# A change to a kernel

A Trainium2 kernel in Tile. Each change is traced through the code before it is run; then its result is given, and at the end why.

## The inputs

From the reference program:

~~~python
D_MODEL = 1024
BATCH = 1
SEQ = 256
DEPTH = 2
DEC_BATCH = 1
DEC_SEQ = 32
PAST_LEN = 128
CHUNK = 64
Q_BLOCK = 128
D_PLE = 256
FOX_HEADS = 8
FOX_HEAD_DIM = 64
FOX_W = FOX_HEADS * FOX_HEAD_DIM
MLA_HEADS = 8
MLA_Q_RANK = 256
MLA_KV_RANK = 128
MLA_NOPE = 64
MLA_ROPE = 32
MLA_V = 64
MLA_W = MLA_HEADS * MLA_V
ROPE_THETA = 10000.0
D_FF = 2816
N_EXPERTS = 8
TOP_K = 2
D_FF_EXPERT = 2816
N_DENSE = (DEPTH + 1) // 2
N_MOE = DEPTH // 2
DN_ALPHA = (2 * DEPTH) ** 0.25
DN_BETA = (8 * DEPTH) ** -0.25
LN_EPS = 1e-5
RMS_EPS = 1e-6
NEG_INF = -1e30
IN_SIZES = (FOX_W, FOX_W, FOX_W, FOX_HEADS, MLA_Q_RANK, MLA_KV_RANK, MLA_ROPE, D_MODEL, D_MODEL)
IN_WIDTH = 3 * FOX_W + FOX_HEADS + MLA_Q_RANK + MLA_KV_RANK + MLA_ROPE + 2 * D_MODEL
kernel_name = 'hybrid_fox_mla_streaming_step'
~~~

The reference program's inputs, by name, type and shape:

~~~text
x_prompt: float32 [1, 256, 1024]
x_sample: float32 [1, 32, 1024]
cache_fox_k: float32 [2, 1, 128, 8, 64]
cache_fox_v: float32 [2, 1, 128, 8, 64]
cache_fox_logf: float32 [2, 1, 128, 8]
cache_mla_ckv: float32 [2, 1, 128, 128]
cache_mla_krope: float32 [2, 1, 128, 32]
p_prompt: float32 [2, 1, 256, 256]
p_sample: float32 [2, 1, 32, 256]
w_in: float32 [2, 1024, 4008]
b_fox_f: float32 [2, 8]
g_mla_cq: float32 [2, 256]
w_mla_qb: float32 [2, 256, 768]
g_mla_ckv: float32 [2, 128]
w_mla_kvb: float32 [2, 128, 1024]
w_o_fox: float32 [2, 512, 1024]
w_o_mla: float32 [2, 512, 1024]
w_out: float32 [2, 1024, 1024]
ln_mix_g: float32 [2, 1024]
ln_mix_b: float32 [2, 1024]
w_ffn_gate: float32 [1, 1024, 2816]
w_ffn_up: float32 [1, 1024, 2816]
w_ffn_down: float32 [1, 2816, 1024]
w_router: float32 [1, 1024, 8]
b_router: float32 [1, 8]
w_moe_gate: float32 [1, 8, 1024, 2816]
w_moe_up: float32 [1, 8, 1024, 2816]
w_moe_down: float32 [1, 8, 2816, 1024]
w_ple_proj: float32 [2, 256, 1024]
w_ple_gate: float32 [2, 1024, 1024]
ln_ffn_g: float32 [2, 1024]
ln_ffn_b: float32 [2, 1024]
~~~

## The kernel

This version passes the check below. Parts that the changes do not touch are left out, as marked.

~~~python
from contextlib import ExitStack
import numpy as np
import concourse.bass as bass
import concourse.tile as tile
from concourse import mybir
F32 = mybir.dt.float32
F32R = mybir.dt.float32r
I32 = mybir.dt.int32
BF16 = mybir.dt.bfloat16
AF = mybir.ActivationFunctionType
ALU = mybir.AluOpType
AX = mybir.AxisListType
ENG = mybir.EngineType
PSUM = bass.MemoryType.PSUM
P = 128
T = 288
TP = 256
TS = 32
PAST = 128
NK = T + PAST
D = 1024
KD = D // P
H = 8
HD = 64
FF = 2816
KF = FF // P
NE = 8
DEPTH = 2
ALPHA = (2 * DEPTH) ** 0.25
LN_EPS = 1e-5
RMS_EPS = 1e-6
NEG = -1e30
MLA_SCALE = 96 ** -0.5
CB = 8
PC = 832
GB = FF // 256
NCH = 2 * GB + KF // 2
NVEC = 36
QOFF, KOFF, VOFF, FOFF, CQOFF, CKVOFF, KROFF, GAOFF, GBOFF = (
    0, 512, 1024, 1536, 1544, 1800, 1928, 1960, 2984)
def plan():
    tiles, where = [], {}
    def lin(key, name, idx, kc, cols):
        for m, segs in enumerate(cols):
            where[key, m] = len(tiles)
            for k in range(kc):
                tiles.append((name, idx, k * P, segs))
    def runs(off, n):
        return [[(off + m * P, P)] for m in range(n)]
    for l in range(DEPTH):
# ... lines 51 to 60 left out
        for m in range(8):
            where[(l, "oa"), m] = len(tiles)
            tiles += [("w_o_fox", l, k * P, [(m * P, P)]) for k in range(4)]
            where[(l, "ob"), m] = len(tiles)
            tiles += [("w_o_mla", l, k * P, [(m * P, P)]) for k in range(4)]
        lin((l, "out"), "w_out", l, KD, runs(0, 8))
        lin((l, "pp"), "w_ple_proj", l, 2, runs(0, 8))
        lin((l, "pg"), "w_ple_gate", l, KD, runs(0, 8))
        if l % 2 == 0:
            for m in range(KF):
                where[(l, "fg"), m] = len(tiles)
                tiles += [("w_ffn_gate", l // 2, k * P, [(m * P, P)]) for k in range(KD)]
                where[(l, "fu"), m] = len(tiles)
                tiles += [("w_ffn_up", l // 2, k * P, [(m * P, P)]) for k in range(KD)]
            lin((l, "fd"), "w_ffn_down", l // 2, KF, runs(0, 8))
    while len(tiles) % CB:
        tiles.append(None)
    return tiles, where
TILES, WHERE = plan()
def pack(inp):
    f = np.float32
    a = {k: np.asarray(v) for k, v in inp.items()}
    n = len(TILES)
    ws = np.zeros((n // CB, P, CB, P), f)
    for t, d in enumerate(TILES):
        if d is None:
# ... lines 87 to 89 left out
        for off, w in segs:
            if off is not None:
                ws[t // CB, :, t % CB, c:c + w] = a[name][idx, k0:k0 + P, off:off + w]
            c += w
    gu = np.stack([a["w_moe_gate"][0].reshape(NE, 2, 4, P, GB, 256),
# ... lines 95 to 98 left out
    def fm(x):
        return np.ascontiguousarray(x.T.reshape(-1, P, x.shape[0]).transpose(1, 0, 2))
# ... lines 101 to 123 left out
    return {
        "ws": ws.reshape(n // CB, P, CB * P),
        "we": we,
        "xT": fm(x),
# ... lines 128 to 142 left out
OUTS = {"y": (T, D), "ok": (DEPTH, HD, H, T), "ov": (DEPTH, T, 512), "olf": (DEPTH, H, T),
        "ock": (DEPTH, P, T), "okr": (DEPTH, 32, T)}
def unpack(r):
    y, ok, ov = r["y"], r["ok"], r["ov"].reshape(DEPTH, T, H, HD)
    ok = ok.transpose(0, 3, 2, 1)
    lf, ck, kr = (r[n].transpose(0, 2, 1) for n in ("olf", "ock", "okr"))
    def cut(z, s):
        return np.ascontiguousarray(z[:, None, s])
    out = [np.ascontiguousarray(y[None, :TP]), np.ascontiguousarray(y[None, TP:])]
    for s in (slice(0, TP), slice(TP, T)):
        out += [cut(z, s) for z in (ok, ov, lf, ck, kr)]
    return tuple(out)
class Net:
    def __init__(self, ctx, tc, i, o):
        self.ctx, self.tc, self.nc, self.i, self.o = ctx, tc, tc.nc, i, o
        self.flip = 0
        self.chunks = {}
    def pool(self, name, bufs=1, stack=None, **kw):
        if "space" not in kw:
            kw.setdefault("reuse_waits", "tile")
        return (stack or self.ctx).enter_context(self.tc.tile_pool(name=name, bufs=bufs, **kw))
    def weight(self, t, cut=CB * P):
        n, j = divmod(t, CB)
        if n not in self.chunks:
            nc = self.nc
            raw = self.wpool.tile([P, CB * P], F32, tag="raw", bufs=3, name="raw")
            nc.sync.dma_start(raw, self.i["ws"][n])
            wh = self.wpool.tile([P, CB * P], F32R, tag="wh", bufs=3, name="wh")
            wl = self.wpool.tile([P, CB * P], F32R, tag="wl", bufs=3, name="wl")
            nc.scalar.activation(wh, raw, AF.Copy)
            for eng, s in ((nc.vector, slice(0, cut)), (nc.gpsimd, slice(cut, CB * P))):
                if s.start < s.stop:
                    eng.tensor_tensor(wl[:, s], raw[:, s], wh[:, s].bitcast(F32), op=ALU.subtract)
            self.chunks = {k: v for k, v in self.chunks.items() if k > n - 3}
            self.chunks[n] = (wh, wl)
        wh, wl = self.chunks[n]
        return wh[:, j * P:(j + 1) * P], wl[:, j * P:(j + 1) * P]
    def mm3(self, ps, w, x, start, stop):
        nc = self.nc
        nc.tensor.matmul(ps, w[0], x[0], start=start, stop=False)
        nc.tensor.matmul(ps, w[0], x[1], start=False, stop=False)
        nc.tensor.matmul(ps, w[1], x[0], start=False, stop=stop)
    def linear(self, key, m, xs, start=True, stop=True, ps=None):
        if ps is None:
            ps = self.pmm.tile([P, 512], F32, tag="mm", name="mm")[:, :T]
        t = WHERE[key, m]
        for k, x in enumerate(xs):
            self.mm3(ps, self.weight(t + k), x, start and k == 0, stop and k == len(xs) - 1)
        return ps
    def pieces(self, hi, lo):
        return [(hi[:, k, :], lo[:, k, :]) for k in range(hi.shape[1])]
    def split(self, hi, lo, src, scale=None):
        nc = self.nc
        if scale is None:
            nc.scalar.activation(hi, src, AF.Copy)
            nc.vector.tensor_tensor(lo, src, hi.bitcast(F32), op=ALU.subtract)
        else:
            nc.scalar.activation(hi, src, AF.Copy, scale=scale)
            nc.vector.scalar_tensor_tensor(lo, src, scale, hi.bitcast(F32), op0=ALU.mult, op1=ALU.subtract)
    def copy(self, dst, src, scale=1.0):
        nc = self.nc
        self.flip ^= 1
        if self.flip:
            nc.scalar.activation(dst, src, AF.Copy, scale=scale)
        elif scale == 1.0:
            nc.vector.tensor_copy(dst, src)
        else:
            nc.vector.tensor_scalar(dst, src, scale, None, op0=ALU.mult)
    def constants(self):
        nc, i = self.nc, self.i
        c = self.cpool
        self.ident = c.tile([P, P], F32, name="ident")
        mk = self.wpool.tile([P, CB * P], F32, tag="raw", bufs=3, name="mk")[:, 0:4 * P].rearrange("p (a b) -> p a b", a=4)
        nc.gpsimd.dma_start(mk, i["masks"].rearrange("p (a b) -> p a b", a=4))
        nc.gpsimd.tensor_copy(self.ident, mk[:, 2, :])
        self.mk = c.tile([P, 3, P], BF16, name="mkb")
        nc.gpsimd.tensor_copy(self.mk, mk[:, 0:3, :])
        self.tri = c.tile([P, P], F32, name="tri")
        nc.gpsimd.tensor_copy(self.tri, mk[:, 3, :])
        self.cs = c.tile([P, T], F32, name="cs")
        nc.gpsimd.dma_start(self.cs, i["cs"])
        self.vec = c.tile([P, DEPTH * NVEC], F32, name="vec")
        nc.gpsimd.dma_start(self.vec, i["vec"])
        self.wr = c.tile([P, KD, NE], F32, name="wr")
        self.br = c.tile([P, NE], F32, name="br")
        self.iota = c.tile([P, P], F32, name="iota")
        self.ones = c.tile([P, P], F32, name="ones")
        nc.vector.memset(self.ones, 1.0)
        self.mean = c.tile([P, P], F32, name="meanw")
        nc.vector.memset(self.mean, 1.0 / D)
        self.eps = c.tile([P, 2], F32, name="eps")
        nc.vector.memset(self.eps[:, 0:1], LN_EPS)
        nc.vector.memset(self.eps[:, 1:2], RMS_EPS)
    def late_constants(self):
        nc, i = self.nc, self.i
        nc.gpsimd.dma_start(self.wr, i["wr"].rearrange("p (k e) -> p k e", k=KD))
        nc.gpsimd.dma_start(self.br, i["br"].to_broadcast([P, NE]))
        nc.gpsimd.dma_start(self.iota, i["iota"][:, 0:P])
    def col(self, l, j):
        return self.vec[:, l * NVEC + j:l * NVEC + j + 1]
    def rms(self, parts, n, stack):
        nc = self.nc
        ps = self.ps_s.tile([P, 512], F32, tag="s", name="rmsp")[:, :T]
        for k, x in enumerate(parts):
            sq = self.att.tile([P, T], F32, tag="sq", bufs=2, name="sq")
            nc.scalar.activation(sq, x, AF.Square)
            nc.tensor.matmul(ps, self.ones, sq, start=k == 0, stop=k == len(parts) - 1)
        r = self.att.tile([P, T], F32, tag="rstd", name="rstd")
        nc.scalar.activation(r, ps, AF.Sqrt, bias=self.eps[:, 1:2], scale=1.0 / n)
        nc.vector.reciprocal(r, r)
        return r
    def mixer(self, l):
# ... lines 255 to 257 left out
        qa = att.tile([HD + 2, H, T], F32, name="qa")
        ka = att.tile([HD + 2, H, NK], F32, name="ka")
        qm = att.tile([P, H, T], F32, name="qm")
        km = att.tile([P, H, NK], F32, name="km")
        vf = att.tile([P, 4, 512], F32, name="vf")
        vm = att.tile([P, 4, 512], F32, name="vm")
        ck = att.tile([P, NK], F32, name="ck")
        lf = att.tile([H, NK], F32, name="lf")
# ... lines 266 to 274 left out
        f = att.tile([H, T], F32, tag="tm", bufs=4, name="f")
        e = att.tile([H, T], F32, tag="tm", bufs=4, name="e")
        u = att.tile([H, T], F32, tag="tm", bufs=4, name="u")
# ... lines 278 to 287 left out
        cum = att.tile([H, NK], F32, name="cum")
# ... lines 289 to 295 left out
        ncum = att.tile([H, NK], F32, name="ncum")
# ... lines 297 to 299 left out
        t1 = att.tile([P, T], F32, tag="tm", bufs=4, name="t1")
        t2 = att.tile([P, T], F32, tag="tm", bufs=4, name="t2")
        kr = att.tile([P, T], F32, tag="tm", bufs=4, name="kr")
# ... lines 303 to 309 left out
        rk = att.tile([P, T], F32, tag="tm", bufs=4, name="rk")
# ... lines 311 to 313 left out
        nc.sync.dma_start(o["ock"][l], ck[:, 0:T])
        ckh = att.tile([P, NK], F32R, name="ckh")
        ckl = att.tile([P, NK], F32R, name="ckl")
        self.split(ckh, ckl, ck)
        cq = att.tile([P, 2, T], F32, name="cq")
        for m in range(2):
            nc.vector.tensor_copy(cq[:, m, :], self.linear(key, 2 + m, xs))
        r = self.rms([cq[:, m, :] for m in range(2)], 256, att)
        cqh = att.tile([P, 2, T], F32R, name="cqh")
        cql = att.tile([P, 2, T], F32R, name="cql")
        for m in range(2):
            nc.vector.scalar_tensor_tensor(cq[:, m, :], cq[:, m, :], self.col(l, 32 + m), r, op0=ALU.mult, op1=ALU.mult)
        self.split(cqh, cql, cq)
        for m in range(4):
            ps = self.linear(key, 4 + m, xs)
            for b in range(2):
                self.copy(ka[0:HD, 2 * m + b, 0:T], ps[64 * b:64 * b + 64])
        nc.sync.dma_start(o["ok"][l], ka[0:HD, :, 0:T])
        for m in range(4):
            ps = self.linear(key, 8 + m, xs)
            for b in range(2):
                self.copy(qa[0:HD, 2 * m + b, :], ps[64 * b:64 * b + 64], scale=0.125)
        for m in range(4):
            vt = att.tile([P, T], F32, tag="tm", bufs=4, name="vt")
            self.copy(vt, self.linear(key, 12 + m, xs))
            pt = self.ps_t.tile([P, 512], F32, tag="t", name="pt")
            for b, n in enumerate((P, P, TS)):
                nc.tensor.transpose(pt[0:n, b * P:(b + 1) * P], vt[:, b * P:b * P + n], self.ident)
            self.copy(vf[:, 0:2, m * P:(m + 1) * P], pt[:, 0:2 * P].rearrange("p (b c) -> p b c", b=2))
            self.copy(vf[0:TS, 2, m * P:(m + 1) * P], pt[0:TS, 2 * P:3 * P])
        for b, n in enumerate((P, P, TS)):
            nc.sync.dma_start(o["ov"][l, b * P:b * P + n, :], vf[0:n, b, :])
        cqs = self.pieces(cqh, cql)
        for h in range(H):
            ps = self.linear((l, "qb"), h, cqs)
            nc.vector.tensor_tensor(qm[:, h, :], ps, self.cs, op=ALU.mult)
        for m in range(4):
            ps = self.pmm.tile([P, 512], F32, tag="mm", name="kvp")[:, :NK]
            self.mm3(ps, self.weight(WHERE[(l, "kvb"), m]), (ckh, ckl), True, True)
            for b in range(2):
                self.copy(km[0:HD, 2 * m + b, :], ps[64 * b:64 * b + 64])
        w0 = WHERE[(l, "kvb"), 4]
        assert w0 % CB <= CB - 4
        self.weight(w0)
        wh, wl = (z[:, (w0 % CB) * P:(w0 % CB) * P + 512] for z in self.chunks[w0 // CB])
        for b, c0 in enumerate((0, P, 2 * P, T)):
            n = TS if b == 2 else P
            ps = self.pmm.tile([P, 512], F32, tag="mm", name="kvv")
            s = slice(c0, c0 + P)
            self.mm3(ps, (ckh[:, s], ckl[:, s]), (wh, wl), True, True)
            self.copy(vm[0:n, b, :], ps[0:n])
        self.attend(qa, ka, vf, HD + 2, 1.0, 0, self.oah, self.oal)
        self.attend(qm, km, vm, P, MLA_SCALE, 1, self.obh, self.obl)
    def attend(self, q, k, v, kd, scale, mask, oh, ol):
        nc, att = self.nc, self.att
        for b in range(3):
            nq = TS if b == 2 else P
            q0 = b * P
            k0, kn = ((0, P), (0, 2 * P), (TP, TS + PAST))[b]
            per = (4, 2, 3)[b]
            if b < 2:
                blocks = [(j * P, P, j) for j in range(b + 1)]
            else:
                blocks = [(0, TS, 2), (TS, PAST, 3)]
            op = self.ps_o.tile([P, 512], F32, tag="o", name="op")
            sums = att.tile([P, H], F32, tag="sums", bufs=3, name="sums")
            for h0 in range(0, H, per):
                nh = min(per, H - h0)
                sp = self.ps_s.tile([P, 512], F32, tag="s", name="sp")
                s3 = sp[0:nq, 0:nh * kn].rearrange("p (h t) -> p h t", h=nh)
                masked = b < 2 or mask == 0
                for j in range(nh):
                    nc.tensor.matmul(s3[:, j, :], q[0:kd, h0 + j, q0:q0 + nq], k[0:kd, h0 + j, k0:k0 + kn],
                                     start=True, stop=not masked)
                    if masked:
                        m0, mn = (0, TS) if b == 2 else (b * P, P)
                        nc.tensor.matmul(s3[:, j, m0:m0 + mn], self.mk[0:nq, 2, 0:nq], self.mk[0:nq, mask, 0:mn],
                                         start=False, stop=True)
                mx = att.tile([P, 4], F32, tag="mx", bufs=4, name="mx")
                nc.vector.tensor_reduce(mx[0:nq, 0:nh], s3, axis=AX.X, op=ALU.max, negate=True)
                if scale != 1.0:
                    nc.vector.tensor_scalar(mx[0:nq, 0:nh], mx[0:nq, 0:nh], scale, None, op0=ALU.mult)
                pr = att.tile([P, 512], F32, tag="pr", bufs=3, name="pr")
                p3 = pr[0:nq, 0:nh * kn].rearrange("p (h t) -> p h t", h=nh)
                for j in range(nh):
                    nc.scalar.activation(p3[:, j, :], s3[:, j, :], AF.Exp, bias=mx[0:nq, j:j + 1], scale=scale,
                                         accum_out=sums[0:nq, h0 + j:h0 + j + 1])
                pts = []
                if b < 2:
                    pt = self.ps_t.tile([P, 512], F32, tag="t", name="ptp")
                    pts_sb = att.tile([P, 512], F32, tag="pts", bufs=3, name="pts")
                    for j in range(nh):
                        for z, (t0, tn, vb) in enumerate(blocks):
                            c = (j * len(blocks) + z) * P
                            nc.tensor.transpose(pt[:, c:c + P], p3[:, j, t0:t0 + P], self.ident)
                    self.copy(pts_sb, pt)
                    for j in range(nh):
                        for z, (t0, tn, vb) in enumerate(blocks):
                            c = (j * len(blocks) + z) * P
                            pts.append((j, z, vb, pts_sb[:, c:c + P]))
                else:
                    pt = self.ps_t.tile([P, 512], F32, tag="t", name="ptp")
                    pts_sb = att.tile([P, 512], F32, tag="pts", bufs=3, name="pts")
                    for j in range(nh):
                        nc.tensor.transpose(pt[0:TS, j * TS:(j + 1) * TS], p3[:, j, 0:TS], self.ident[0:nq, 0:nq])
                        nc.tensor.transpose(pt[:, 256 + j * TS:256 + (j + 1) * TS], p3[:, j, TS:TS + PAST],
                                            self.ident[0:nq, 0:nq])
                    self.copy(pts_sb[0:TS, 0:nh * TS], pt[0:TS, 0:nh * TS])
                    self.copy(pts_sb[:, 256:256 + nh * TS], pt[:, 256:256 + nh * TS])
                    for j in range(nh):
                        pts.append((j, 0, 2, pts_sb[0:TS, j * TS:(j + 1) * TS]))
                        pts.append((j, 1, 3, pts_sb[:, 256 + j * TS:256 + (j + 1) * TS]))
                for j, z, vb, w in pts:
                    h = h0 + j
                    kn2 = w.shape[0]
                    nc.tensor.matmul(op[0:nq, h * HD:(h + 1) * HD], w, v[0:kn2, vb, h * HD:(h + 1) * HD],
                                     start=z == 0, stop=z == len(blocks) - 1)
            rs = att.tile([P, H], F32, tag="rs", bufs=2, name="rs")
            nc.vector.reciprocal(rs[0:nq], sums[0:nq])
            ob = att.tile([P, H, HD], F32, tag="ob", name="ob")
            nc.vector.tensor_tensor(ob[0:nq], op[0:nq].rearrange("p (h d) -> p h d", h=H),
                                    rs[0:nq, :, None].to_broadcast([nq, H, HD]), op=ALU.mult)
            pt = self.ps_t.tile([P, 512], F32, tag="t", name="pto")
            obf = ob.rearrange("p h d -> p (h d)")
            p4 = pt[:, 0:4 * nq].rearrange("p (c t) -> p c t", c=4)
            for c in range(4):
                nc.tensor.transpose(p4[:, c, :], obf[0:nq, c * P:(c + 1) * P], self.ident[0:nq, 0:nq])
            self.split(oh[:, :, q0:q0 + nq], ol[:, :, q0:q0 + nq], p4)
    def stat_sum(self, c, rc):
        nc = self.nc
        sq = self.work.tile([P, T], F32, tag="sqw", bufs=2, name="sqw")
        nc.scalar.activation(sq, rc, AF.Square)
        if c == 0:
            self.s1 = self.work.tile([P, T], F32, tag="s1", name="s1")
            self.s2 = self.work.tile([P, T], F32, tag="s2", name="s2")
            nc.gpsimd.tensor_copy(self.s1, rc)
            nc.gpsimd.tensor_copy(self.s2, sq)
        else:
            nc.gpsimd.tensor_tensor(self.s1, self.s1, rc, op=ALU.add)
            nc.vector.tensor_tensor(self.s2, self.s2, sq, op=ALU.add)
        if c == KD - 3:
            warm = self.work.tile([P, 1], F32, tag="warm", name="warm")
            nc.scalar.activation(warm, sq[:, 0:1], AF.Sqrt)
    def norm_apply(self, l, off, r, last, head, ms, after):
        nc = self.nc
        pm, pv = [self.ps_s.tile([P, 512], F32, tag="s", name=n)[:, :T] for n in ("pm", "pv")]
        for ps, z in zip((pm, pv), (self.s1, self.s2)):
            nc.tensor.matmul(ps, self.mean, z, start=True, stop=False)
        m2 = self.work.tile([P, T], F32, tag="s1", name="m2")
        rstd = self.work.tile([P, T], F32, tag="s2", name="lrstd")
        mu = self.work.tile([P, T], F32, tag="mu", name="mu")
        with self.tc.manual_schedule(engines={ENG.DVE, ENG.Activation, ENG.Pool}):
            last()
            c = KD - 1
            sq = self.work.tile([P, T], F32, tag="sqw", bufs=2, name="sqw")
            nc.scalar.activation(sq, r[:, c, :], AF.Square)
            nc.tensor.matmul(pm, self.mean, r[:, c, :], start=False, stop=True)
            nc.tensor.matmul(pv, self.mean, sq, start=False, stop=True)
            todo = [lambda m=m: head(m) for m in ms]
            def fill(n):
                for _ in range(min(n, len(todo))):
                    todo.pop(0)()
            nc.scalar.activation(m2, pm, AF.Square)
            nc.scalar.activation(mu, pm, AF.Copy)
            nc.vector.tensor_tensor(rstd, pv, m2, op=ALU.subtract)
            nc.vector.tensor_scalar(rstd, rstd, 0.0, None, op0=ALU.max)
            fill(2)
            nc.scalar.activation(rstd, rstd, AF.Sqrt, bias=self.eps[:, 0:1])
            def sub(c, eng):
                eng.tensor_tensor(r[:, c, :], r[:, c, :], mu, op=ALU.subtract)
            sub(0, nc.vector)
            sub(1, nc.gpsimd)
            sub(2, nc.gpsimd)
            nc.vector.reciprocal(rstd, rstd)
            fill(1)
            self.weight(after, 512)
            fill(2)
            for c in range(3, KD):
                sub(c, nc.gpsimd)
            for c in range(KD + 1):
                if c < KD:
                    g, b = self.col(l, off + c), self.col(l, off + 8 + c)
                    t = r[:, c, :]
                    nc.vector.tensor_tensor(t, t, rstd, op=ALU.mult)
                    nc.scalar.activation(self.xh[:, c, :], t, AF.Identity, scale=g, bias=b)
                    fill(1)
                    eng = nc.vector if c < 3 else nc.gpsimd
                    eng.tensor_scalar(self.x[:, c, :], t, g, b, op0=ALU.mult, op1=ALU.add)
                if c:
                    p = c - 1
                    nc.vector.tensor_tensor(self.xl[:, p, :], self.x[:, p, :], self.xh[:, p, :].bitcast(F32), op=ALU.subtract)
                if c == 4:
                    self.weight(after + CB)
    def pp_load(self, l):
        nc = self.nc
        p = self.work.tile([P, 2, T], F32, tag="p", name="p")
        nc.gpsimd.dma_start(p, self.i["pT"][l])
        ph = self.work.tile([P, 2, T], F32R, tag="ph", name="ph")
        pl = self.work.tile([P, 2, T], F32R, tag="pl", name="pl")
        self.split(ph, pl, p)
        self.p = self.pieces(ph, pl)
    def pp(self, l, m):
        self.nc.scalar.activation(self.ple[:, m, :], self.linear((l, "pp"), m, self.p), AF.Copy, scale=0.5)
    def pgate(self, l, ms=range(8)):
        nc = self.nc
        for m in ms:
            ps = self.linear((l, "pg"), m, self.pieces(self.xh, self.xl))
            t = self.gts.tile([P, T], F32, tag=("oah", "oal", "obh", "obl")[m % 4], name="pgt")
            nc.scalar.activation(t, ps, AF.Tanh, scale=0.5)
            nc.vector.scalar_tensor_tensor(self.ple[:, m, :], t, 1.0, self.ple[:, m, :], op0=ALU.add, op1=ALU.mult)
    def phase(self, l):
        nc = self.nc
        st = ExitStack()
        self.gts = g = self.pool(f"gts{l}", stack=st)
        self.oah = g.tile([P, 4, T], F32R, tag="oah", name="oah")
        self.oal = g.tile([P, 4, T], F32R, tag="oal", name="oal")
        self.obh = g.tile([P, 4, T], F32R, tag="obh", name="obh")
        self.obl = g.tile([P, 4, T], F32R, tag="obl", name="obl")
        ta = g.tile([P, KD, T], F32, tag="ta", name="ta")
        tb = g.tile([P, KD, T], F32, tag="tb", name="tb")
        with ExitStack() as sa:
            self.att = self.pool(f"att{l}", stack=sa)
            self.mixer(l)
        xs = self.pieces(self.xh, self.xl)
        for m in range(16):
            ps = self.linear((l, "gate"), m, xs)
            nc.scalar.activation((tb if m % 2 else ta)[:, m // 2, :], ps, AF.Tanh, scale=0.5)
        if l % 2:
            self.ring = self.pool("ring", side="right")
        with ExitStack() as sm:
            self.work = self.pool(f"wk{l}", stack=sm)
            mg = self.pool(f"mg{l}", stack=sm)
            mh = mg.tile([P, KD, T], F32R, name="mh")
            ml = mg.tile([P, KD, T], F32R, name="ml")
            oa, ob = self.pieces(self.oah, self.oal), self.pieces(self.obh, self.obl)
            for m in range(8):
                a = self.linear((l, "oa"), m, oa)
                u1 = self.work.tile([P, T], F32, tag="u1", bufs=2, name="u1")
                nc.vector.scalar_tensor_tensor(u1, ta[:, m, :], 1.0, a, op0=ALU.add, op1=ALU.mult)
                b = self.linear((l, "ob"), m, ob)
                u2 = self.work.tile([P, T], F32, tag="u2", bufs=2, name="u2")
                nc.vector.scalar_tensor_tensor(u2, tb[:, m, :], 1.0, b, op0=ALU.add, op1=ALU.mult)
                nc.gpsimd.tensor_tensor(u1, u1, u2, op=ALU.add)
                self.split(mh[:, m, :], ml[:, m, :], u1, scale=0.5)
                if l % 2 and m % 2:
                    self.moe_load(m // 2, mh[0:1, m, 0:1].bitcast(F32))
            r = g.tile([P, KD, T], F32, tag="tb", name="r")
            ms = self.pieces(mh, ml)
            self.pp_load(l)
            for m in range(8):
                if m == 7:
                    self.weight(WHERE[(l, "pp"), 0])
                ps = self.linear((l, "out"), m, ms)
                def evict():
                    nc.vector.scalar_tensor_tensor(r[:, m, :], self.x[:, m, :], ALPHA, ps, op0=ALU.mult, op1=ALU.add)
                if m < 7:
                    evict()
                    self.stat_sum(m, r[:, m, :])
                if l % 2 and m % 2:
                    self.moe_load(4 + m // 2, r[0:1, m - 1, 0:1])
            self.weight(WHERE[(l, "pp"), 4])
            self.ple = g.tile([P, KD, T], F32, tag="ta", name="ple")
            self.norm_apply(l, 0, r, evict, lambda m: self.pp(l, m), range(8), WHERE[(l, "pg"), 0])
        return st
    def ffn(self, l):
        nc = self.nc
        with ExitStack() as st:
            self.work = self.pool(f"wf{l}", stack=st)
            hp = self.pool(f"hp{l}", stack=st)
            hh = hp.tile([P, KF, T], F32R, name="hh")
            hl = hp.tile([P, KF, T], F32R, name="hl")
            r = hp.tile([P, KD, T], F32, name="r2")
            self.pgate(l)
            xs = self.pieces(self.xh, self.xl)
            for m in range(8):
                nc.vector.scalar_tensor_tensor(self.ple[:, m, :], self.x[:, m, :], ALPHA, self.ple[:, m, :],
                                               op0=ALU.mult, op1=ALU.add)
            for m in range(KF):
                a = self.linear((l, "fg"), m, xs)
                b = self.linear((l, "fu"), m, xs)
                s = self.work.tile([P, T], F32, tag="si", bufs=2, name="si")
                nc.scalar.activation(s, a, AF.Silu)
                nc.vector.tensor_tensor(s, s, b, op=ALU.mult)
                self.split(hh[:, m, :], hl[:, m, :], s)
            hs = self.pieces(hh, hl)
            for m in range(8):
                ps = self.linear((l, "fd"), m, hs)
                def evict():
                    nc.vector.tensor_tensor(r[:, m, :], self.ple[:, m, :], ps, op=ALU.add)
                if m < 7:
                    evict()
                    self.stat_sum(m, r[:, m, :])
            self.norm_apply(l, 16, r, evict, None, (), WHERE[(l + 1, "in"), 0])
    def route(self):
        nc, i, m1 = self.nc, self.i, self.m1
        wr, br = self.wr, self.br
        lg = m1.tile([P, 3, NE], F32, name="lg")
        nc.gpsimd.memset(lg, 0.0)
        ps = self.ps_t.tile([P, 512], F32, tag="t", name="lgp")[:, 0:24].rearrange("p (b e) -> p b e", b=3)
        for b, n in enumerate((P, P, TS)):
            for k in range(KD):
                nc.tensor.matmul(ps[0:n, b, :], self.x[:, k, b * P:b * P + n], wr[:, k, :], start=k == 0, stop=k == KD - 1)
        bb = br[:, None, :].to_broadcast([P, 2, NE])
        nc.vector.tensor_tensor(lg[:, 0:2], ps[:, 0:2], bb, op=ALU.add)
        nc.vector.tensor_tensor(lg[0:TS, 2], ps[0:TS, 2], br[0:TS], op=ALU.add)
        io = m1.tile([P, NE], F32, name="io")
        nc.vector.tensor_scalar(io, self.iota[:, 0:NE], -float(NE), None, op0=ALU.add)
        io3 = io[:, None, :].to_broadcast([P, 3, NE])
        def top(src, tag):
            mx = m1.tile([P, 3], F32, name="mx" + tag)
            nc.vector.tensor_reduce(mx, src, axis=AX.X, op=ALU.max)
            sel = m1.tile([P, 3, NE], F32, name="sel" + tag)
            nc.vector.tensor_tensor(sel, src, mx[:, :, None].to_broadcast([P, 3, NE]), op=ALU.is_equal)
            nc.vector.tensor_tensor(sel, sel, io3, op=ALU.mult)
            ix = m1.tile([P, 3], F32, name="ix" + tag)
            nc.vector.tensor_reduce(ix, sel, axis=AX.X, op=ALU.min)
            nc.vector.tensor_tensor(sel, io3, ix[:, :, None].to_broadcast([P, 3, NE]), op=ALU.is_equal)
            return mx, sel
        mx1, s1 = top(lg, "1")
        nc.vector.scalar_tensor_tensor(lg, s1, -3e38, lg, op0=ALU.mult, op1=ALU.add)
        mx2, s2 = top(lg, "2")
        nc.vector.tensor_tensor(mx2, mx2, mx1, op=ALU.subtract)
        nc.scalar.activation(mx2, mx2, AF.Exp)
        nc.vector.tensor_scalar(mx1, mx2, 1.0, None, op0=ALU.add)
        nc.vector.reciprocal(mx1, mx1)
        nc.vector.tensor_tensor(mx2, mx2, mx1, op=ALU.mult)
        sel = m1.tile([P, 3, NE], F32, name="sel")
        nc.vector.tensor_tensor(sel, s1, s2, op=ALU.add)
        nc.vector.memset(sel[32:64, 2, :], 0.0)
        nc.vector.memset(sel[64:128, 2, :], 0.0)
        nc.vector.tensor_tensor(s1, s1, mx1[:, :, None].to_broadcast([P, 3, NE]), op=ALU.mult)
        nc.vector.tensor_tensor(s2, s2, mx2[:, :, None].to_broadcast([P, 3, NE]), op=ALU.mult)
        nc.vector.tensor_tensor(s1, s1, s2, op=ALU.add)
        self.gate = m1.tile([P, NE, 3], F32, name="gate")
        nc.vector.tensor_copy(self.gate.rearrange("p e b -> p b e"), s1)
        self.gh = m1.tile([P, 3, NE], F32R, name="gh")
        self.gl = m1.tile([P, 3, NE], F32R, name="gl")
        self.split(self.gh, self.gl, s1)
        ps = self.ps_t.tile([P, 512], F32, tag="t", name="posp")
        p1, p2 = (ps[:, z:z + 24].rearrange("p (b e) -> p b e", b=3) for z in (0, 32))
        nc.tensor.matmul(ps[:, 0:24], self.tri, sel.rearrange("p b e -> p (b e)"), start=True, stop=True)
        nc.tensor.matmul(ps[:, 32:56], self.ones, sel.rearrange("p b e -> p (b e)"), start=True, stop=True)
        pos = m1.tile([P, 3, NE], F32, name="pos")
        nc.vector.tensor_copy(pos, p2)
        cnt = m1.tile([P, NE], F32, name="cnt")
        nc.vector.tensor_tensor(pos[:, 1], pos[:, 0], pos[:, 1], op=ALU.add)
        nc.vector.tensor_tensor(cnt, pos[:, 1], pos[:, 2], op=ALU.add)
        nc.vector.tensor_tensor(pos[:, 2], p1[:, 2], pos[:, 1], op=ALU.add)
        nc.vector.tensor_tensor(pos[:, 1], p1[:, 1], pos[:, 0], op=ALU.add)
        nc.vector.tensor_copy(pos[:, 0], p1[:, 0])
        nc.vector.scalar_tensor_tensor(pos, pos, 1.0, sel, op0=ALU.add, op1=ALU.mult)
        nc.vector.tensor_scalar(pos, pos, -1.0, None, op0=ALU.add)
        self.pos = pos
        self.over = m1.tile([P, 2, NE, 3], F32, name="over")
        for j in range(2):
            nc.vector.tensor_scalar(self.over[:, j].rearrange("p e b -> p b e"), pos, -float(P * (j + 1)), None, op0=ALU.add)
        most = m1.tile([P, 1], F32, name="most")
        nc.vector.tensor_reduce(most, cnt, axis=AX.X, op=ALU.max)
        nc.vector.tensor_scalar(most, most, float(P), None, op0=ALU.is_gt)
        flag = m1.tile([P, 1], I32, name="flag")
        nc.vector.tensor_copy(flag, most)
        self.flag = nc.values_load(flag[0:1, 0:1], min_val=0, max_val=1)
    def tokens(self):
        nc, m1 = self.nc, self.m1
        self.th = m1.tile([P, 3, D], F32R, name="th")
        self.tl = m1.tile([P, 3, D], F32R, name="tl")
        nc.gpsimd.memset(self.th[:, 2, :].bitcast(F32), 0.0)
        nc.gpsimd.memset(self.tl[:, 2, :].bitcast(F32), 0.0)
        for b, n in enumerate((P, P, TS)):
            for z in range(2):
                pt = self.ps_t.tile([P, 512], F32, tag="t", name="tp")
                for c in range(4):
                    nc.tensor.transpose(pt[0:n, c * P:(c + 1) * P], self.x[:, 4 * z + c, b * P:b * P + n], self.ident)
                s = slice(512 * z, 512 * z + 512)
                self.split(self.th[0:n, b, s], self.tl[0:n, b, s], pt[0:n])
    def add_ple(self):
        nc = self.nc
        for m in range(KD):
            c = self.ple[:, m, :]
            nc.vector.scalar_tensor_tensor(c, self.x[:, m, :], ALPHA, c, op0=ALU.mult, op1=ALU.add)
        self.acc = self.cpool.tile([P, 3, D], F32, tag="x", name="acc")
        for b, n in enumerate((P, P, TS)):
            for z in range(2):
                pt = self.ps_t.tile([P, 512], F32, tag="t", name="plep")
                for c in range(4):
                    nc.tensor.transpose(pt[0:n, c * P:(c + 1) * P], self.ple[:, 4 * z + c, b * P:b * P + n], self.ident)
                self.copy(self.acc[0:n, b, 512 * z:512 * z + 512], pt[0:n])
    def moe_load(self, n, after=None):
        if n not in self.mraw:
            raw = self.ring.tile([P, 2048], F32, tag="mraw", bufs=8, name="mraw")
            if after is not None:
                self.nc.gpsimd.tensor_copy(raw[0:1, 0:1], after)
            self.nc.sync.dma_start(raw, self.i["we"][n])
            self.mraw[n] = raw
    def moe_weight(self, n, q):
        nc = self.nc
        if (n, q) not in self.mspl:
            self.moe_load(n)
            src = self.mraw[n][:, 1024 * q:1024 * q + 1024]
            wh = self.wpool.tile([P, 1024], F32R, tag="wh", bufs=3, name="mwh")
            wl = self.wpool.tile([P, 1024], F32R, tag="wl", bufs=3, name="mwl")
            nc.scalar.activation(wh, src, AF.Copy)
            for eng, s in ((nc.vector, slice(0, PC)), (nc.gpsimd, slice(PC, 1024))):
                eng.tensor_tensor(wl[:, s], src[:, s], wh[:, s].bitcast(F32), op=ALU.subtract)
            self.mspl = {(n, q): (wh, wl)}
        return self.mspl[n, q]
    def mps(self, name):
        self.mflip ^= 1
        if self.mflip:
            return self.ps_g.tile([P, 512], F32, tag="g", name=name)
        return self.pmm.tile([P, 512], F32, tag="mm", name=name)
    def gather(self, es):
        nc = self.nc
        pool = self.m1 if es[0] == 0 else self.m2
        w = P * len(es)
        pm = pool.tile([P, 3, w], F32R, tag="pm", name="pm")
        for j, e in enumerate(es):
            for b in range(3):
                nc.vector.tensor_scalar(pm[:, b, j * P:j * P + P], self.iota, self.pos[:, b, e:e + 1], None, op0=ALU.is_equal)
        bufs = [self.m1 if e % 3 == 0 else self.m2 for e in es]
        xg = [[q.tile([P, KD, P], F32R, tag=f"xg{z}{e % 3}", name=f"xg{z}") for z in range(2)] for q, e in zip(bufs, es)]
        per = 512 // w
        for z, src in enumerate((self.th, self.tl)):
            for c0 in range(0, KD, per):
                ps = self.mps("gp")
                for c in range(per):
                    for b in range(3):
                        nc.tensor.matmul(ps[:, c * w:(c + 1) * w], src[:, b, (c0 + c) * P:(c0 + c + 1) * P], pm[:, b, :],
                                         start=b == 0, stop=b == 2)
                p4 = ps.rearrange("p (c j s) -> p c j s", c=per, j=len(es))
                for j in range(len(es)):
                    dst = xg[j][z][:, c0:c0 + per, :]
                    if z:
                        nc.vector.tensor_copy(dst, p4[:, :, j, :])
                    else:
                        nc.scalar.activation(dst, p4[:, :, j, :], AF.Copy)
        for j, e in enumerate(es):
            ps = self.mps("ptp")
            for b in range(3):
                nc.tensor.transpose(ps[:, b * P:(b + 1) * P], pm[:, b, j * P:j * P + P].bitcast(F32), self.ident)
            pt = bufs[j].tile([P, 3 * P], F32R, tag=f"pt{e % 3}", name="pt")
            nc.scalar.activation(pt, ps[:, 0:3 * P], AF.Copy)
            ps = self.mps("gsp")
            for b in range(3):
                nc.tensor.matmul(ps[:, 0:NE], pm[:, b, j * P:j * P + P], self.gh[:, b, :], start=b == 0, stop=False)
                nc.tensor.matmul(ps[:, 0:NE], pm[:, b, j * P:j * P + P], self.gl[:, b, :], start=False, stop=b == 2)
            gs = self.m1.tile([P, 1], F32, tag="gs", bufs=3, name="gs")
            nc.vector.tensor_copy(gs, ps[:, e:e + 1])
            self.sent[e] = (xg[j], gs, pt)
    def scatter(self, z, dn, gs, pt):
        nc, m2 = self.nc, self.m2
        dh = m2.tile([P, 512], F32R, tag="dh", name="dh")
        dl = m2.tile([P, 512], F32R, tag="dl", name="dl")
        nc.scalar.activation(dh, dn[z], AF.Copy, scale=gs)
        nc.vector.scalar_tensor_tensor(dl, dn[z], gs, dh.bitcast(F32), op0=ALU.mult, op1=ALU.subtract)
        for b, n in enumerate((P, P, TS)):
            ps = self.mps("scp")
            nc.tensor.matmul(ps, pt[:, b * P:(b + 1) * P], dh, start=True, stop=False)
            nc.tensor.matmul(ps, pt[:, b * P:(b + 1) * P], dl, start=False, stop=True)
            a = self.acc[0:n, b, 512 * z:512 * z + 512]
            nc.vector.tensor_tensor(a, a, ps[0:n], op=ALU.add)
    def experts(self):
        nc, m2 = self.nc, self.m2
        todo = None
        for e in range(NE):
            xg, gs, pt = self.sent[e]
            hts = []
            for g in range(GB):
                ps = self.pmm.tile([P, 512], F32, tag="mm", name="gu")
# ... lines 783 to 786 left out
                h = m2.tile([P, 256], F32, tag="h", bufs=3, name="h")
                nc.scalar.activation(h, ps[:, 0:256], AF.Silu)
                nc.vector.tensor_tensor(h, h, ps[:, 256:512], op=ALU.mult)
                tp = self.ps_t.tile([P, 512], F32, tag="t", name="htp")[:, 0:256]
                for c in range(2):
                    nc.tensor.transpose(tp[:, c * P:(c + 1) * P], h[:, c * P:(c + 1) * P], self.ident)
                hh = m2.tile([P, 256], F32R, tag="hh", bufs=GB + 1, name="hh")
                hl = m2.tile([P, 256], F32R, tag="hl", bufs=GB + 1, name="hl")
                self.split(hh, hl, tp)
                hts.append((hh, hl))
                if g == 1 and todo is not None:
                    for z in range(2):
                        self.scatter(z, *todo)
                    todo = None
            if e % 2 == 0 and e + 1 < NE:
                self.gather(range(e + 1, min(e + 3, NE)))
            dn = [self.ps_d.tile([P, 512], F32, tag="d", name="dn") for z in range(2)]
# ... lines 804 to 812 left out
    def overflow(self):
        tc = self.tc
        with tc.If(self.flag > 0):
            for j in range(2):
                with tc.For_i(0, NE) as e:
                    self.spill(j, e)
    def spill(self, j, e):
        nc, m2 = self.nc, self.m2
        cur = self.m1.tile([P, 6], F32, tag="cur", name="cur")
        nc.vector.tensor_copy(cur[:, 0:3], self.over[:, j].rearrange("p e b -> p (e b)")[:, bass.ds(e * 3, 3)])
        nc.vector.tensor_copy(cur[:, 3:6], self.gate.rearrange("p e b -> p (e b)")[:, bass.ds(e * 3, 3)])
        pp = self.wpool.tile([P, 6, P], F32, tag="raw", bufs=3, name="opp")
        pm, pt = pp[:, 0:3, :], pp[:, 3:6, :].rearrange("p b c -> p (b c)")
        for b in range(3):
            nc.vector.tensor_scalar(pm[:, b, :], self.iota, cur[:, b:b + 1], None, op0=ALU.is_equal)
        xg = m2.tile([P, KD, P], F32, tag="xg01", name="oxg")
        for c0 in (0, 4):
            ps = self.ps_g.tile([P, 512], F32, tag="g", name="ogp")
            for c in range(4):
                for b in range(3):
                    for src in (self.th, self.tl):
                        w = src[:, b, (c0 + c) * P:(c0 + c + 1) * P].bitcast(F32)
                        nc.tensor.matmul(ps[:, c * P:(c + 1) * P], w, pm[:, b, :],
                                         start=b == 0 and src is self.th, stop=b == 2 and src is self.tl)
            nc.vector.tensor_copy(xg[:, c0:c0 + 4, :].rearrange("p c s -> p (c s)"), ps)
        ps = self.ps_g.tile([P, 512], F32, tag="g", name="ogs")
        for b in range(3):
            nc.tensor.matmul(ps[:, 0:1], pm[:, b, :], cur[:, 3 + b:4 + b], start=b == 0, stop=b == 2)
        gs = self.m1.tile([P, 1], F32, tag="gs", bufs=3, name="ogs")
        nc.vector.tensor_copy(gs, ps[:, 0:1])
        ps = self.ps_g.tile([P, 512], F32, tag="g", name="opt")
# ... lines 844 to 846 left out
        def load(c, q):
            w = self.wpool.tile([P, 1024], F32, tag="raw", bufs=3, name="ow")
            src = self.i["we"][bass.ds(e * NCH + c, 1), :, 1024 * q:1024 * q + 1024]
            nc.sync.dma_start(w, src.rearrange("o p c -> (o p) c"))
            return w
        hts = []
        for g in range(GB):
            ps = self.pmm.tile([P, 512], F32, tag="mm", name="ogu")
# ... lines 855 to 858 left out
            h = m2.tile([P, 256], F32, tag="h", bufs=3, name="oh")
            nc.scalar.activation(h, ps[:, 0:256], AF.Silu)
            nc.vector.tensor_tensor(h, h, ps[:, 256:512], op=ALU.mult)
            tp = self.ps_t.tile([P, 512], F32, tag="t", name="otp")[:, 0:256]
            for c in range(2):
                nc.tensor.transpose(tp[:, c * P:(c + 1) * P], h[:, c * P:(c + 1) * P], self.ident)
            ht = m2.tile([P, 256], F32, tag="hh" if g < 6 else "hl", bufs=GB + 1, name="oht")
            nc.vector.tensor_copy(ht, tp)
            hts.append(ht)
        dn = [self.ps_d.tile([P, 512], F32, tag="d", name="odn") for z in range(2)]
# ... lines 869 to 873 left out
        for z in range(2):
            do = m2.tile([P, 512], F32, tag="dh", name="odo")
            nc.vector.tensor_scalar(do, dn[z], gs, None, op0=ALU.mult)
            for b, n in enumerate((P, P, TS)):
                ps = self.ps_g.tile([P, 512], F32, tag="g", name="osc")
# ... lines 879 to 881 left out
    def final(self):
        nc, m2 = self.nc, self.m2
        lg = m2.tile([P, D], F32, name="flg")
        lb = m2.tile([P, D], F32, name="flb")
        nc.gpsimd.dma_start(lg, self.i["lg"].to_broadcast([P, D]))
        nc.gpsimd.dma_start(lb, self.i["lb"].to_broadcast([P, D]))
        for b, n in enumerate((P, P, TS)):
            a = self.acc[0:n, b, :]
            st = m2.tile([P, 2, 6], F32, tag="st", bufs=3, name="st")
            mv = m2.tile([P, 2], F32, tag="mv", bufs=3, name="mv")
            sd = m2.tile([P, 2], F32, tag="sd", bufs=3, name="sd")
# ... lines 893 to 902 left out
    def run(self):
# ... lines 904 to 909 left out
        with ExitStack() as sx:
            with ExitStack() as sp:
# ... lines 912 to 914 left out
                self.x = self.cpool.tile([P, KD, T], F32, tag="x", name="x")
                self.xh = xp.tile([P, KD, T], F32R, name="xh")
                self.xl = xp.tile([P, KD, T], F32R, name="xl")
# ... lines 918 to 940 left out
def build(tc, i, o):
    with ExitStack() as ctx:
        Net(ctx, tc, i, o).run()
def kernel(**inputs):
    import concourse.bacc as bacc
    from concourse.bass_utils import run_bass_kernel_spmd
    nc = bacc.Bacc("TRN2", target_bir_lowering=False, num_devices=1)
    arrays = pack(inputs)
    i = {n: nc.dram_tensor(n, a.shape, mybir.dt.from_np(a.dtype), kind="ExternalInput").ap() for n, a in arrays.items()}
    o = {n: nc.dram_tensor(n, s, F32, kind="ExternalOutput").ap() for n, s in OUTS.items()}
    with tile.TileContext(nc, schedule_with_timeline_sim=True) as tc:
        build(tc, i, o)
    r = run_bass_kernel_spmd(nc, [arrays], core_ids=[0])
    return unpack(r.results[0])
~~~

## The check

Each version is built for the chip and then run in the instruction-level simulator with its race detector on. The run must end, and the outputs must be finite and agree with the reference within bounds. A version can fail by a data race, a semaphore race, a deadlock, NaN or inf, wrong values, a read of memory that it has not written, or a refusal by the build. The simulator fills memory that was never written with NaN and refuses most reads of bytes that still belong to an earlier tile. Tile gives a tile its slot at its first write; tiles of one tag take their slots in the order in which the code first writes them, while other ready work may be reordered; a deadlock over slots is found when the kernel is built.

## Change 1, to the kernel above

~~~diff
--- before.py
+++ after.py
@@ -486,7 +486,7 @@
             sub(2, nc.gpsimd)
             nc.vector.reciprocal(rstd, rstd)
             fill(1)
-            self.weight(after, 512)
+            self.weight(after[0], 512)
             fill(2)
             for c in range(3, KD):
                 sub(c, nc.gpsimd)
@@ -502,8 +502,8 @@
                 if c:
                     p = c - 1
                     nc.vector.tensor_tensor(self.xl[:, p, :], self.x[:, p, :], self.xh[:, p, :].bitcast(F32), op=ALU.subtract)
-                if c == 4:
-                    self.weight(after + CB)
+                if c in (3, 6):
+                    self.weight(after[c // 3])
     def pp_load(self, l):
         nc = self.nc
         p = self.work.tile([P, 2, T], F32, tag="p", name="p")
@@ -573,7 +573,7 @@
                     self.moe_load(4 + m // 2, r[0:1, m - 1, 0:1])
             self.weight(WHERE[(l, "pp"), 4])
             self.ple = g.tile([P, KD, T], F32, tag="ta", name="ple")
-            self.norm_apply(l, 0, r, evict, lambda m: self.pp(l, m), range(8), WHERE[(l, "pg"), 0])
+            self.norm_apply(l, 0, r, evict, lambda m: self.pp(l, m), range(8), [WHERE[(l, "pg"), m] for m in range(3)])
         return st
     def ffn(self, l):
         nc = self.nc
@@ -603,7 +603,10 @@
                 if m < 7:
                     evict()
                     self.stat_sum(m, r[:, m, :])
-            self.norm_apply(l, 16, r, evict, None, (), WHERE[(l + 1, "in"), 0])
+            t = [WHERE[(l + 1, "in"), m] for m in range(5)]
+            self.weight(t[0])
+            self.weight(t[1])
+            self.norm_apply(l, 16, r, evict, None, (), t[2:5])
     def route(self):
         nc, i, m1 = self.nc, self.i, self.m1
         wr, br = self.wr, self.br
~~~

### Trace

1. The diff, hunk by hunk.
 - `norm_apply`, first site: `self.weight(after, 512)` becomes `self.weight(after[0], 512)`; tags raw, wh, wl of `wpool`, 3 slots each.
 - `norm_apply`, second site: one chunk at `c == 4` becomes two, `after[1]` at c = 3 and `after[2]` at c = 6; same tags.
 - `phase`: passes the list of tile indices of pg 0, 1, 2.
 - `ffn`: loads in 0 and in 1 of layer l+1 before `norm_apply`, then passes in 2, 3, 4 as `after`.
 No PSUM tag, shape or semaphore is named directly.

2. Indices. `after` is indexed at 0, at 3 // 3 = 1 and at 6 // 3 = 2. The list in `phase` has 3 entries, and `t[2:5]` has 3. Both callers shown pass a list. `lin` with `kc = KD = 8` gives 8 tiles per m for pg, and `CB = 8`. The visible groups have multiples of 8 tiles: oa/ob 64, out 64, pp 16, pg 64, fg/fu 352, fd 176. Lines 51 to 60 of `plan` are left out. The in group contracts over the 8 pieces `xs`, so each m is 8 tiles, at least one chunk's worth. The indices are legal.

3. Does the third preload in `phase` have a slot? Let out 7 be chunk n. At m = 7 pp 0 (n+1) is loaded first, then `linear` loads n, then `self.weight(WHERE[(l, "pp"), 4])` loads n+2. The three slots hold n, n+1, n+2. In the block, `fill(2)` and `fill(1)` run pp 0 to 2, and then pg 0 (n+3) can take n's slot, since out 7 reads n and is traced earlier. `fill(2)` runs pp 3 and pp 4, and the loop runs pp 5, 6, 7 at c = 0, 1, 2. At c = 3, n+4 can take n+1's slot, whose last reader is pp 3. At c = 6, n+5 can take n+2's slot, whose last reader is pp 7 at c = 2. Every reader of the replaced chunks precedes the load in the code.

4. Are the pg chunks still in the dictionary when read? Loading n+5 keeps `k > n+2`, that is n+3, n+4, n+5. `pgate` begins with pg 0 = n+3, a hit, then n+4 and n+5; pg 3 loads n+6 into the slot that pg 0 leaves. In layer 0 `ffn` calls `self.pgate(l)` before any other weight. For layer 1 the call sits in `run`, left out; whether a `moe_weight` precedes it cannot be read. Nothing printed fails here.

5. The operands of the added loads: `self.weight(after[k])` uses the default cut 1024, so `slice(cut, CB * P)` is empty and the Pool part is skipped by `if s.start < s.stop`. VectorE does the whole [128, 1024] subtraction, SBUF to SBUF, legal and complete. The load is a `sync` DMA, outside the manually scheduled engines.

6. Now `ffn` at l = 0. Let fd 7 end in chunk N. fd 7 covers tiles 154 to 175 of its group, chunks N-2, N-1 and N; all three wh slots hold these. `self.weight(t[0])` loads N+1 (in 0) into the slot of N-2. `self.weight(t[1])` loads N+2 (in 1) into that of N-1. Their earlier readers are fd matmuls already traced, so both can proceed. The dictionary now holds N, N+1, N+2.

7. In `norm_apply`, `ms` is empty, so every `fill` does nothing. `self.weight(after[0], 512)` loads N+3 (in 2), with `k > N`: dictionary N+1, N+2, N+3, and all three slots belong to layer 1's in group. No reader of these has been traced.

8. At c = 3, `self.weight(after[1])` loads N+4 (in 3). Does it block on a slot held by in 0? The filter `k > n - 3` keeps `k > N+1`, so (N+1) is dropped from the dictionary, with no matmul ever having taken it. That tile's accessors are only its own activation and subtraction, so its release is reachable and N+4 can take the slot. At c = 6 N+5 (in 4) drops N+2 likewise. So the block itself can finish. The dictionary is N+3, N+4, N+5: in 2, in 3, in 4. The loads of in 0 and in 1 were thrown away.

9. What does `mixer(1)` do first? Lines 266 to 313 are partly left out. The first printed linear is `self.linear(key, 2 + m, xs)` for cq, then 4 + m, 8 + m, 12 + m. Before it, `ck` is already stored by `nc.sync.dma_start(o["ock"][l], ck[:, 0:T])` and split, and the forget gate and `kr` have been formed. Their projections must be the remaining in 0 and in 1, which therefore come before in 2 in the code.

10. For in 0, `weight` finds N+1 missing and makes new raw, wh, wl tiles. The filter is now `k > N-2`, so N+3, N+4, N+5 stay in the dictionary beside N+1: four entries over `bufs=3`. Later in 2, in 3 and in 4 will be hits on the old tiles, so those tiles keep readers still to come.

11. Can the new wh get a slot? All three are held by in 2, in 3 and in 4, and each is released only after its matmuls. The earliest of these is in 2 (N+3). So the activation writing wh for in 0 waits for the matmuls of in 2.

12. Could the matmuls of in 2 run ahead, since the TensorE order is not fixed there? They write a tile of tag "mm" from `linear`. Tiles of one tag are first written in code order, so the "mm" tile of in 0 must be first written before that of in 2, provided that the hidden call uses the default `ps=None`, as every printed call does. The first write for in 0 is a matmul reading the missing wh. The cycle is: wh(in 0) waits for release of wh(in 2), then matmul in 2, then its PSUM tile behind that of in 0, then matmul in 0, then wh(in 0). More PSUM slots do not break it, since the order of first writes is at fault.

13. Could stale data be read instead? The old tiles of in 2 to 4 are never released early, and the discarded tiles of in 0 and in 1 have no later handle in the dictionary. No overwritten bytes are read; the failure is a wait.

14. Weighing. The `phase` half is sound on the printed lines. The `ffn` half preloads five chunks into a ring of three, evicts the two needed first, and reloads in 0 against three live tiles. This cycle does not depend on timing and would be met while slots are assigned at build time. The remaining doubt is the unseen start of `mixer` and its PSUM choice. The forecast is a deadlock over the wh/wl slots, found when the kernel is built.

Verdict before the run: it deadlocks (chance of passing: 5 in 100).

### Result

The version deadlocked.

~~~text
DeadlockException: Deadlock detected!
Tile wh_5273 (needed by I-5275, InstActivation from kernel.py::172) is waiting for a slot of tag 'wh' (without tag= or offset=, a tile's tag is its name) of pool 'wts' (bufs=3); all of that tag's slots are held by wh_5184, wh_5211, wh_5229.
Tile raw_5507 (needed by I-5508, InstDMACopy from kernel.py::169) is waiting for a slot of tag 'raw' (without tag= or offset=, a tile's tag is its name) of pool 'wts' (bufs=3); all of that tag's slots are held by raw_5271, raw_5332, raw_5474.
If the tiles on a line above must be live at the same time, raise bufs= for their tag or give some of them another tag.
  line 954, in kernel: with tile.TileContext(nc, schedule_with_timeline_sim=True) as tc:
~~~

## Trying a fix

Steps 8 to 12 found this: wh_5273 waits for a 'wh' slot while wh_5184, wh_5211 and wh_5229, by that account in 2, in 3 and in 4, await readers. The repair must stop `t[2:5]` evicting unread in 0 and in 1; at most three chunks may be preloaded.

~~~diff
--- before.py
+++ after.py
@@ -607,5 +607,5 @@
             self.weight(t[0])
             self.weight(t[1])
-            self.norm_apply(l, 16, r, evict, None, (), t[2:5])
+            self.norm_apply(l, 16, r, evict, None, (), t[0:3])
     def route(self):
         nc, i, m1 = self.nc, self.i, self.m1
~~~

Inside `norm_apply`, in 0 and in 1 are now dictionary hits, and only in 2 is loaded, at c = 6, into the slot of the last fd 7 chunk. Three unread chunks fill three slots, and in 3 can follow in 0. The early preloads and the third pg preload stay. The remaining risk is layer 1: if left-out `run` lines use `moe_weight` before `pgate`, three held pg chunks could deadlock. That order is unlikely. Chance of passing: 88 in 100.

The patched version passed the check.

The pass confirms that three unread preloads fit, and shows the left-out `run` order feared in the forecast does no harm here; that "unlikely" was a guess. The patch cures the fault for the check; it was not run on a chip. Given up are the early in 3 and in 4 and, for layer 0's `ffn`, the cut of 512 that gave Pool half a subtraction. `t[3]` and `t[4]` stay unused.

## Why change 1 failed

The rule comes from the code: `weight` drops entries by `k > n - 3`, read or not, and tags raw, wh and wl have three slots each. At most three chunks can therefore be loaded ahead of their first reader. Before the change the kernel loaded in 0 and in 1 there, and nothing later, so neither was evicted and one slot stayed open for in 2.

On a chip. The build stops while the instructions are being ordered, so no program exists and nothing reaches a chip.

The trace in hindsight. The forecast was right, and by the real cause. Steps 8, 10 and 11 decided it and hold.

Step 9 inferred from left-out mixer lines that in 0 and in 1 are used before in 2; the message and the pass of the patched version fit this. Step 12 assumed the default `ps=None` in a hidden call, and its PSUM link is not shown by the message. Step 4 left open what precedes layer 1's `pgate`; the patched version keeps the three pg preloads and passes, which settles that doubt for this check.

To carry over. When a change preloads more chunks through a cache that evicts by index, count the chunks loaded before the first use against both the filter and `bufs`. Check that the chunk needed first is still in the dictionary, because a reload behind live later chunks can leave no slot.
